# A change to a kernel

A Trainium2 kernel in Tile for eight cores. Each change is traced through the code before it is run; then its result is given, and at the end why.

## The inputs

From the reference program:

~~~python
D_MODEL = 1024
BATCH = 1
SEQ = 512
DEPTH = 2
N_A_LAYERS = DEPTH // 2
N_B_LAYERS = DEPTH - N_A_LAYERS
MEM_LEN = 256
MEM_HEADS = 4
MEM_HEAD_DIM = 64
MEM_W = MEM_HEADS * MEM_HEAD_DIM
MIX_W = D_MODEL
MAIN_W = MIX_W - MEM_W
GLA_HEADS = 4
GLA_DV = MAIN_W // GLA_HEADS
GLA_DK = GLA_DV // 2
GLA_RANK = 16
GLA_GATE_NORM = 16.0
GLA_CHUNK = 16
NSA_HEADS = 12
NSA_GROUPS = 4
NSA_HEAD_DIM = MAIN_W // NSA_HEADS
NSA_REP = NSA_HEADS // NSA_GROUPS
CMP_BLOCK = 32
CMP_STRIDE = 16
CMP_HIDDEN = 128
SEL_BLOCK = 64
SEL_TOPK = 16
WINDOW = 512
Q_BLOCK = 64
REL_BUCKETS = 32
REL_MAX_DIST = 128
FFN_DIM = 2816
CONV_WIDTH = 3
EPS = 1e-6
GLA_SIZES = (GLA_HEADS * GLA_DK, GLA_HEADS * GLA_DK, GLA_HEADS * GLA_DV, GLA_HEADS * GLA_DV, GLA_RANK, MEM_W)
GLA_IN = sum(GLA_SIZES)
NSA_SIZES = (NSA_HEADS * NSA_HEAD_DIM, NSA_HEADS * 3, MEM_W)
NSA_IN = sum(NSA_SIZES)
SHARED_KV_W = 6 * NSA_GROUPS * NSA_HEAD_DIM
kernel_name = 'hybrid_gla_nsa_yoco_trunk'
~~~

The reference program's inputs, by name, type and shape, before any split over the cores:

~~~text
x: bfloat16 [1, 512, 1024]
mem: bfloat16 [1, 256, 1024]
norm_mix: bfloat16 [2, 1024]
norm_mem: bfloat16 [2, 1024]
w_mem_kv: bfloat16 [2, 1024, 512]
w_out: bfloat16 [2, 1024, 1024]
norm_ffn: bfloat16 [2, 1024]
w_up: bfloat16 [2, 1024, 5632]
conv_w: bfloat16 [2, 3, 5632]
conv_b: bfloat16 [2, 5632]
w_down: bfloat16 [2, 2816, 1024]
gla_w_in: bfloat16 [1, 1024, 2576]
gla_w_gate_up: bfloat16 [1, 16, 384]
gla_b_gate: bfloat16 [1, 384]
gla_out_norm: bfloat16 [1, 192]
nsa_w_in: bfloat16 [1, 1024, 1060]
kv_norm: bfloat16 [1024]
w_kv_shared: bfloat16 [1024, 1536]
cmp_pos: bfloat16 [2, 32, 64]
cmp_w1: bfloat16 [2, 2048, 128]
cmp_b1: bfloat16 [2, 128]
cmp_w2: bfloat16 [2, 128, 64]
cmp_b2: bfloat16 [2, 64]
rel_bias: bfloat16 [32, 12]
final_norm: bfloat16 [1024]
~~~

## The kernel

This version passes the check below. Parts that the changes do not touch are left out, as marked.

~~~python
import math
import numpy as np
import ml_dtypes
import concourse.bass as bass
import concourse.tile as tile
from concourse import mybir
BF = mybir.dt.bfloat16
F32 = mybir.dt.float32
F32R = mybir.dt.float32r
I32 = mybir.dt.int32
ACT = mybir.ActivationFunctionType
ALU = mybir.AluOpType
AX = mybir.AxisListType
G8 = [list(range(8))]
EPS = 1e-6
NEG = -1e30
def input_shard_spec():
    return {}
def _bucket(d):
    d = np.maximum(d, 0)
    large = 16 + (
        np.log(np.maximum(d, 1).astype(np.float32) / np.float32(16))
        / np.float32(math.log(128 / 16))
        * np.float32(16)
    ).astype(np.int32)
    large = np.minimum(large, 31)
    return np.where(d < 16, d, large)
def kernel(tc, ins, outs):
# ... lines 29 to 39 left out
    CI, CJ, CM, CO = 0, 128, 256, 320
# ... lines 41 to 57 left out
    toe_d = nc.dram_tensor("toe_scratch", [3, 1024], BF)
# ... lines 59 to 62 left out
    with contextlib.ExitStack() as es:
        W = es.enter_context(tc.sbuf_pool(name="wts", bufs=1))
        A = es.enter_context(tc.sbuf_pool(name="acts", bufs=1))
        PS = es.enter_context(tc.psum_pool(name="ps", bufs=4))
        cur = {}
        def open_pool(name):
            st = contextlib.ExitStack()
            cur["p"] = st.enter_context(tc.sbuf_pool(name=name, bufs=1, reuse_waits="tile"))
            cur["st"] = st
        def close_pool():
            cur["st"].close()
        class _Stage:
            def tile(self, *a, **k):
                return cur["p"].tile(*a, **k)
        L = _Stage()
        def psum(shape, dt=F32, tag="ps", bufs=None):
            kw = {} if bufs is None else {"bufs": bufs}
            return PS.tile(shape, dt, name="psb", tag=tag, **kw)
        def mm(o, l, r, start=True, stop=True):
            nc.tensor.matmul(o, l, r, start=start, stop=stop)
        VD = BF
        VP = BF
        VM = BF
        open_pool("l0")
        ENG = mybir.EngineType
        man = contextlib.ExitStack()
        man.enter_context(tc.manual_schedule(engines={ENG.PE, ENG.DVE, ENG.Activation, ENG.SP}))
        D = nc.sync.dma_start
        DA = nc.scalar.dma_start
        DG = nc.gpsimd.dma_start
        def kview(ap):
            return ap.rearrange("(k p) m -> p k m", p=128)
        xt = [L.tile([128, 1024], BF, name=f"xt{i}") for i in range(4)]
        for i in range(2):
            D(out=xt[i][:], in_=ins["x"][0, i * 128 : (i + 1) * 128, :])
        cst = W.tile([128, 448], BF, name="cst")
# ... lines 99 to 104 left out
        gv = W.tile([64, 128], BF, name="gv")
# ... lines 106 to 110 left out
        wgl = W.tile([128, 8, 656], BF, name="wgl")
# ... lines 112 to 115 left out
        gup = W.tile([112, 96], BF, name="gup")
        DA(out=gup[96:112, :], in_=ins["gla_w_gate_up"][0, :, bass.ds(hd * 96, 96)])
        vec = W.tile([32, 384], BF, name="vec")
        warm = W.tile([128, 512], BF, name="warm")
# ... lines 120 to 124 left out
        memt = [L.tile([128, 1024], BF, name=f"memt{i}") for i in range(2)]
# ... lines 126 to 128 left out
        wmem = W.tile([128, 8, 256], BF, name="wmem")
# ... lines 130 to 133 left out
        flg = W.tile([128, 4], F32, name="flg")
# ... lines 135 to 143 left out
        xr = L.tile([128, 4, 128], BF, name="xr")
        DG(out=xr[:], in_=ins["x"][0].rearrange("(t p) f -> p t f", p=128)[:, :, bass.ds(pid * 128, 128)])
        tbl = W.tile([33, 3], BF, name="tbl")
        nc.vector.memset(tbl[:], NEG)
        DG(out=tbl[0:32, :], in_=ins["rel_bias"][:, bass.ds(hd * 3, 3)])
        oht = W.tile([33, 1024], BF, name="oht")
        DG(out=oht[:], in_=oh_d[:, :])
        wo = [W.tile([128, 4, 2, 128], BF, name=f"wo{l}") for l in range(2)]
        wup = [W.tile([128, 8, 2, 352], BF, name=f"wup{l}") for l in range(2)]
        wdn = [W.tile([128, 3, 1024], BF, name=f"wdn{l}") for l in range(2)]
        def load_layer(l):
            wol = ins["w_out"][l][:, bass.ds(pid * 128, 128)]
            D(out=wo[l][:, :, 0, :], in_=wol[0:768, :].rearrange("(h p) m -> p h m", p=192)[0:128])
            D(out=wo[l][0:64, :, 1, :], in_=wol[0:768, :].rearrange("(h p) m -> p h m", p=192)[128:192])
            D(out=wo[l][64:128, :, 1, :], in_=wol[768:1024, :].rearrange("(h p) m -> p h m", p=64))
            for a in range(2):
                D(out=wup[l][:, :, a, :], in_=kview(ins["w_up"][l][:, bass.ds(pid * 352 + a * 2816, 352)]))
            D(out=wdn[l][:, 0:2, :], in_=kview(ins["w_down"][l][bass.ds(pid * 352, 256), :]))
            D(out=wdn[l][0:96, 2, :], in_=ins["w_down"][l][bass.ds(pid * 352 + 256, 96), :])
        load_layer(0)
        wqa = W.tile([128, 8, 128], BF, name="wqa")
        wqb = W.tile([128, 8, 128], BF, name="wqb")
        wck = W.tile([128, 8, 128], BF, name="wck")
        wvg = W.tile([128, 8, 73], BF, name="wvg")
        w1 = W.tile([128, 16, 128], BF, name="w1")
        w2 = W.tile([128, 64], BF, name="w2")
        posr = W.tile([32, 64], BF, name="posr")
# ... lines 171 to 182 left out
        def gate(*ts):
            for t_ in ts:
                nc.vector.memset(t_, 0)
        MIX, MEM, FFN, KVN = 0, 16, 32, 48
        epst = W.tile([128, 2], F32, name="epst")
        nc.vector.memset(epst[:, 0:1], 1024 * EPS)
        nc.vector.memset(epst[:, 1:2], 192 * EPS)
        mhalf = W.tile([128, 2], F32, name="mhalf")
        nc.gpsimd.memset(mhalf[:], -0.5)
        onesf = W.tile([96, 512], F32, name="onesf")
        nc.gpsimd.memset(onesf[:], 1.0)
        AT = L.tile([128, 2, 128], VD, name="AT")
        nc.gpsimd.memset(AT[:], 0.0)
        identf = W.tile([128, 128], F32, name="identf")
        nc.gpsimd.tensor_copy(identf[:], ident)
        def row_of(rc, name, bufs=2):
            prb = psum([128, 256], tag="po", bufs=2)
            for t in range(2):
                mm(prb[:, t * 128 : (t + 1) * 128], rc[:, t : t + 1].broadcast_to([128, 128]), identf[:])
            rb = A.tile([128, 256], F32, name=name, tag=name, bufs=bufs)
            nc.vector.tensor_copy(rb[:], prb[:])
            return rb
        def rstd(st, name, bufs=2, row=True):
            xs_ = L.tile([128, 2], F32, name="rs_x", tag="rs_x", bufs=2)
            nc.vector.tensor_reduce(xs_[:], st.rearrange("p s t -> p t s"), AX.X, ALU.add)
            rc = A.tile([128, 2], F32, name=name + "c", tag=name + "c", bufs=bufs)
            xe_ = L.tile([128, 2], F32, name="rs_e", tag="rs_e", bufs=2)
            nc.vector.tensor_scalar(xe_[:], xs_[:], 1024 * EPS, None, ALU.add)
            nc.gpsimd.tensor_tensor(rc[:], xe_[:], mhalf[:], ALU.pow)
            return (row_of(rc[:], name, bufs) if row else None), rc
        xT = [A.tile([128, 8, 130], F32, name=f"xT{i}", tag=f"hT{i}") for i in range(2)]
        xT = [x_[:].bitcast(BF)[:, :, 0:256] for x_ in xT]
        def keep_warm(src, n):
            pw_ = psum([128, 512], tag="po", bufs=2)
            for _ in range(n):
                mm(pw_[:, 0 : src.shape[-1]], src[:, 0:128], src)
        def transpose_in(src, dst, rrs=range(4), on_act=False):
            for rr in rrs:
                pt = psum([128, 2, 256], BF, tag="pt", bufs=2)
                for q in range(2):
                    r = rr * 2 + q
                    for i in range(2):
                        nc.tensor.transpose(pt[:, q, i * 128 : (i + 1) * 128], src[i][:, r * 128 : (r + 1) * 128], ident)
                if rr % 2 == 0 and not on_act:
                    nc.vector.tensor_copy(dst[:, rr * 2 : rr * 2 + 2, :], pt[:])
                else:
                    nc.scalar.copy(dst[:, rr * 2 : rr * 2 + 2, :], pt[:])
        xsq = L.tile([128, 4], F32, name="xsq")
        xjd = L.tile([128, 1024], BF, name="xjd")
        xja = L.tile([128, 1024], BF, name="xja")
        def sumsq_dve(src, dst):
            nc.vector.scalar_tensor_tensor(xjd[:], src, 1.0, src, ALU.mult, ALU.mult, accum_out=dst)
        def sumsq_act(src, dst):
            nc.scalar.activation(xja[:], src, ACT.Square, accum_out=dst)
        def fold(dst, gcol, c=None, e=None):
            if c is None:
                (e or nc.vector).tensor_scalar(dst, dst, gcol, None, ALU.mult)
            else:
                (e or nc.vector).tensor_scalar(dst, dst, gcol, c, ALU.mult, ALU.mult)
        def gmix(r):
            return gT[:, MIX + r : MIX + r + 1]
        def projT(w, h, M, tag="ps"):
            p_ = psum([128, 256], tag=tag)
            for r in range(8):
                mm(p_[0:M, :], w(r), h[:, r, :], r == 0, r == 7)
            return p_
        def act_rsqrt(x, n, out):
            t_ = L.tile([128, n], F32, name="ar_t", tag="ar_t", bufs=2)
            nc.scalar.activation(t_[:], x, ACT.Ln, bias=epst[:, 0:1])
            nc.scalar.activation(out, t_[:], ACT.Exp, scale=-0.5)
        keep_warm(warm[:], 14)
        gfc = W.tile([128, 1], F32, name="gfc")
        gT = W.tile([128, 64], F32, name="gT")
# ... lines 256 to 269 left out
        rcx4 = L.tile([128, 4], F32, name="rcx4")
# ... lines 271 to 275 left out
        rbx = [row_of(rcx[i], f"rb{i}") for i in range(2)]
        klr.append(projT(lambda r: wgl[:, r, 0:112], xT[1], 112))
        lrT = L.tile([112, 512], BF, name="lrT")
        kT0 = L.tile([96, 512], F32, name="kT0")
# ... lines 280 to 284 left out
        vT = W.tile([128, 3, 21], F32, name="vT")
        vT0 = W.tile([128, 2, 2], F32, name="vT0")
# ... lines 287 to 293 left out
        az = L.tile([96, 512], F32, name="az")
        nc.scalar.activation(az[:], zT[:], ACT.Abs, bias=bg)
        mz = L.tile([96, 512], F32, name="mz")
# ... lines 297 to 301 left out
        la = L.tile([96, 512], F32, name="la")
        nc.vector.tensor_tensor(la[:], mz[:], az[:], ALU.subtract)
        Bc = L.tile([96, 512], F32, name="Bc")
        nc.vector.tensor_tensor_scan(Bc[:], onesf[:], la[:], 0.0, ALU.mult, ALU.add)
        vtok = L.tile([128, 4, 192], VD, name="vtok")
        def vproj(t):
            pvv = psum([128, 192])
            for r in range(8):
                mm(pvv[:], xT[t // 2][:, r, (t % 2) * 128 : (t % 2 + 1) * 128], wgl[:, r, 272:464], r == 0, r == 7)
            nc.scalar.mul(vtok[:, t, :], pvv[:], rcx4[:, t : t + 1])
        mT = L.tile([128, 8, 256], BF, name="mT")
        msq = L.tile([128, 2], F32, name="msq")
        rcm = L.tile([128, 2], F32, name="rcm")
# ... lines 315 to 321 left out
        GM = ((0, 128), (128, 64))
        pgt = []
        for c0, M in GM:
            pgt.append(projT(lambda r: wgl[:, r, 464 + c0 : 464 + c0 + M], xT[1], M))
        Bp = L.tile([96, 1], F32, name="Bp", tag="Bp")
        nc.vector.tensor_scalar(Bp[:], Bc[:, 255:256], 1.0 / 16, None, ALU.mult)
        Bo = Bc[:, 256:512].rearrange("p (c t) -> p c t", c=4)
        mid = L.tile([96, 4], F32, name="mid", tag="mid")
        nc.vector.tensor_copy(mid[:], Bo[:, :, 31])
        dl = L.tile([96, 4, 64], F32, name="dl", tag="dl")
        nc.vector.tensor_tensor(dl[:], Bo, mid[:].unsqueeze(2).broadcast_to([96, 4, 64]), ALU.subtract)
        ad = L.tile([96, 4], F32, name="ad", tag="ad")
        nc.vector.tensor_tensor(ad[:, 0:1], mid[:, 0:1], Bc[:, 255:256], ALU.subtract)
        nc.vector.tensor_tensor(ad[:, 1:4], mid[:, 1:4], mid[:, 0:3], ALU.subtract)
        gg, eg = [], []
        for mi, (c0, M) in enumerate(GM):
            gg.append(L.tile([128, 256], F32, name="gg", tag="gg", bufs=2))
            eg.append(L.tile([128, 256], F32, name="eg", tag="eg", bufs=2))
        ko = L.tile([96, 256], F32, name="ko", tag="ko")
        ep = L.tile([96, 256], F32, name="ep", tag="ep")
        en = L.tile([96, 256], F32, name="en", tag="en")
# ... lines 343 to 346 left out
        ae = L.tile([96, 4], F32, name="ae")
        nc.scalar.activation(ae[:], ad[:], ACT.Exp, scale=1.0 / 16)
        sumsq_act(memt[1][:], msq[:, 1:2])
        kd = L.tile([96, 256], VD, name="kd")
        qd = L.tile([96, 256], VD, name="qd")
        kob = L.tile([96, 256], VD, name="kob", tag="kob")
        qs = L.tile([96, 256], F32, name="qs")
# ... lines 354 to 358 left out
        wmql = W.tile([128, 8, 64], BF, name="wmql")
        wkl = W.tile([128, 8, 2, 64], BF, name="wkl")
        def fold_hilo(w, g, lo):
            tw = L.tile([128, 8, 64], F32, name="tmpw", tag="tmpw", bufs=2)
            nc.gpsimd.tensor_tensor(tw[:], w, g.unsqueeze(2).broadcast_to([128, 8, 64]), ALU.mult)
            nc.gpsimd.tensor_copy(w, tw[:])
            nc.gpsimd.tensor_tensor(lo, tw[:], w, ALU.subtract)
# ... lines 366 to 379 left out
        ktok = L.tile([128, 4, 96], VD, name="ktok")
        nc.vector.tensor_copy(ktok[:], ptk[:])
        for mi, (c0, M) in enumerate(GM):
# ... lines 383 to 391 left out
        S0 = L.tile([96, 192], F32, name="S0")
        nc.vector.tensor_scalar(S0[:], sp[:], ae[:, 0:1], None, ALU.mult)
        T = [L.tile([96, 192], F32, name=f"T{c}") for c in range(3)]
        Sb = [L.tile([96, 192], VD, name=f"Sb{c}") for c in range(4)]
# ... lines 396 to 405 left out
        Ac = L.tile([64, 4, 64], F32, name="Ac", tag="Ac")
# ... lines 407 to 411 left out
        sumsq_dve(memt[0][:], msq[:, 0:1])
        pmq = psum([64, 256])
        for r in range(8):
            mm(pmq[:], wgl[:, r, 208:272], xT[1][:, r, :], r == 0, False)
            mm(pmq[:], wmql[:, r, :], xT[1][:, r, :], False, r == 7)
        go = L.tile([128, 2, 256], F32, name="go")
        for mi, (c0, M) in enumerate(GM):
            nc.scalar.activation(eg[mi][0:M, :], gg[mi][0:M, :], ACT.Abs)
            nc.scalar.activation(eg[mi][0:M, :], eg[mi][0:M, :], ACT.Exp, scale=-1.0)
            nc.scalar.activation(eg[mi][0:M, :], eg[mi][0:M, :], ACT.Ln, bias=1.0)
            nc.vector.scalar_tensor_tensor(eg[mi][0:M, :], gg[mi][0:M, :], 0.0, eg[mi][0:M, :], ALU.min, ALU.subtract)
            nc.scalar.activation(eg[mi][0:M, :], eg[mi][0:M, :], ACT.Exp)
        act_rsqrt(msq[:], 2, rcm[:])
        mqT = L.tile([64, 256], VM, name="mqT")
        nc.vector.scalar_tensor_tensor(mqT[:], pmq[:], 0.125, rbx[1][0:64, :], ALU.mult, ALU.mult)
        po = [psum([128, 256], tag="po", bufs=2) for _ in range(2)]
        sq = L.tile([128, 2, 256], BF, name="sq", tag="sqg")
        mine0 = [L.tile([128, 256], BF, name=f"mine0{a}") for a in range(2)]
        for mi, (c0, M) in enumerate(GM):
            for t in range(2):
                mm(po[mi][0:M, t * 128 : (t + 1) * 128], vtok[:, 2 + t, c0 : c0 + M], AT[:, t, :], True, False)
                for c in (2 * t, 2 * t + 1):
                    mm(po[mi][0:M, c * 64 : (c + 1) * 64], Sb[c][:, c0 : c0 + M], qd[:, c * 64 : (c + 1) * 64], False, c % 2 == 1)
            nc.scalar.activation(sq[0:M, mi, :], po[mi][0:M, :], ACT.Square)
        for mi, (c0, M) in enumerate(GM):
            og = L.tile([128, 1], F32, name="og", tag="og", bufs=2)
            nc.vector.tensor_scalar(og[0:M, :], vT0[0:M, mi, 1:2], math.sqrt(192.0), None, ALU.mult)
            nc.vector.scalar_tensor_tensor(go[0:M, mi, :], gg[mi][0:M, :], og[0:M, :], eg[mi][0:M, :], ALU.mult, ALU.mult)
        for mi, (c0, M) in enumerate(GM):
            nc.vector.tensor_tensor(go[0:M, mi, :], po[mi][0:M, :], go[0:M, mi, :], ALU.mult)
        pkm = psum([128, 256])
        for r in range(8):
            mm(pkm[:], wmem[:, r, 0:128], mT[:, r, :], r == 0, False)
            mm(pkm[:], wkl[:, r], mT[:, r, :], False, r == 7)
        pss = psum([128, 256])
        for mi, (c0, M) in enumerate(GM):
            mm(pss[:], ones[0:M, :], sq[0:M, mi, :], mi == 0, mi == 1)
        rbm = row_of(rcm[:], "rbm", 1)
        rsg = L.tile([128, 256], F32, name="rsg", tag="rsg")
        nc.scalar.activation(rsg[:], pss[:], ACT.Ln, bias=epst[:, 1:2])
        nc.scalar.activation(rsg[:], rsg[:], ACT.Exp, scale=-0.5)
        kmT = [A.tile([64, 256], VM, name=f"kmT{l}") for l in range(2)]
        nc.vector.tensor_tensor(kmT[0][:], pkm[0:64, :], rbm[0:64, :], ALU.mult)
        vm = A.tile([128, 2, 128], BF, name="vm")
        def vmem(t):
            pvm = psum([128, 128])
            for r in range(8):
                mm(pvm[:], mT[:, r, t * 128 : (t + 1) * 128], wmem[:, r, 128:256], r == 0, r == 7)
            nc.scalar.mul(vm[:, t, :], pvm[:], rcm[:, t : t + 1])
        vmem(0)
        PTm = L.tile([128, 2, 256], BF, name="PTm", tag="PTm")
        ss, nms, pes, sms = [], [], [], []
        for t in range(2):
            s = psum([128, 256], tag="po", bufs=2)
            mm(s[:], mqT[:, t * 128 : (t + 1) * 128], kmT[0][:])
            ss.append(s)
        nc.vector.tensor_tensor(mine0[0][:], go[:, 0, :], rsg[:], ALU.mult)
        for t in range(2):
            nms.append(L.tile([128, 1], F32, name="nm", tag="nm", bufs=4))
            nc.vector.tensor_reduce(nms[t][:], ss[t][:], AX.X, ALU.max, negate=True)
            pes.append(L.tile([128, 256], BF, name="pe_", tag="pem", bufs=2))
            sms.append(L.tile([128, 1], F32, name="sm", tag="sm", bufs=4))
            nc.scalar.activation(pes[t][:], ss[t][:], ACT.Exp, bias=nms[t][:], accum_out=sms[t][:])
        vmem(1)
        nc.vector.tensor_tensor(mine0[1][0:64, :], go[0:64, 1, :], rsg[0:64, :], ALU.mult)
        ptr = psum([128, 2, 256], BF, tag="pt", bufs=2)
        for t in range(2):
            rc = L.tile([128, 1], F32, name="rc", tag="rc", bufs=4)
            nc.vector.reciprocal(rc[:], sms[t][:])
            pn = L.tile([128, 256], BF, name="pn", tag="pnm", bufs=2)
            nc.vector.tensor_scalar(pn[:], pes[t][:], rc[:], None, ALU.mult)
            for kb in range(2):
                nc.tensor.transpose(ptr[:, kb, t * 128 : (t + 1) * 128], pn[:, kb * 128 : (kb + 1) * 128], ident)
            if t == 0:
                nc.vector.tensor_tensor(kmT[1][:], pkm[64:128, :], rbm[64:128, :], ALU.mult)
        nc.vector.tensor_copy(PTm[:, 0, :], ptr[:, 0, :])
        nc.scalar.copy(PTm[:, 1, :], ptr[:, 1, :])
        om = psum([128, 256], tag="po", bufs=2)
        for kb in range(2):
            mm(om[64:128, :], vm[:, kb, 0:64], PTm[:, kb, :], kb == 0, kb == 1)
        nc.vector.tensor_copy(mine0[1][64:128, :], om[64:128, :])
        pg2 = psum([128, 32], BF)
        nc.tensor.transpose(pg2[:], gv[32:64, :], ident[32:64, 32:64])
        nc.vector.tensor_copy(gT[:, 32:64], pg2[:])
        pv = psum([128, 3, 32], BF)
# ... lines 497 to 500 left out
        resid = [A.tile([128, 256], F32, name=f"resid{h}", tag=f"res{h}", bufs=2) for h in range(2)]
# ... lines 502 to 506 left out
        def exchange(mine_ap, shape, name, stream, tag=None, bufs=1, a2a=False, pool=None, dt=BF):
            ev = (pool or A).tile(shape, dt, name=name, tag=tag or name, bufs=bufs)
            kw = dict(rearrange="R P S F -> S P R F") if a2a else dict(repeat="R p f -> S p R f")
            with tc.collective(replica_groups=G8, shared_outs=[ev[:]], sems=1, stream=stream) as cc:
                (rv,) = cc.sems
                inc = cc.remote_dma_broadcast_einops(ev[:], mine_ap, remote_sem=rv, **kw)
                cc.wait_inc(rv, inc, acquire=[ev[:]])
            return ev
        all0 = [exchange(mine0[a][:], [128, 8, 256], f"all0{a}", "mn"[a], pool=L) for a in range(2)]
        for r in range(8):
            fold(wup[0][:, r], gT[:, FFN + r : FFN + r + 1], 32.0)
        def fold_l1(r):
            gm = gT[:, MIX + 8 + r : MIX + 8 + r + 1]
            gk = gT[:, KVN + r : KVN + r + 1]
            fold(wqa[:, r], gm, 0.125)
            fold(wqb[:, r], gm, 0.125)
            fold(wck[:, r], gk, 32.0)
            fold(wvg[:, r, 0:64], gk, 32.0)
            fold(wvg[:, r, 64:73], gm)
        for r in range(2):
            fold_l1(r)
        dg = [W.tile([128, 9, 128], BF, name=f"dg{l}") for l in range(2)]
        def diags(l):
            for mt in range(3):
                for j in range(3):
                    nc.scalar.mul(dg[l][:, mt * 3 + j, :], ident, vT[:, mt, l * 6 + j * 2 : l * 6 + j * 2 + 1])
        diags(0)
        X = W.tile([128, 544], BF, name="Xc")
# ... lines 535 to 538 left out
        nc.vector.tensor_copy(X[64:128, 511:543], ppos[0:64, :])
        def wout_half_pieces(pw, l, evs, h, start, stop):
            n = 0
            for a in range(2):
                v = evs[a].rearrange("p (g z) f -> p g z f", z=2)
                for g in range(4):
                    mm(pw, wo[l][:, g, a, :], v[:, g, h], start and n == 0, stop and n == 7)
                    n += 1
        def residual_step(psum_in, h, name, outname, last=False, defer=False):
            hf = L.tile([128, 130], F32, name="hb", tag="hb", bufs=2)
            hb = hf[:].bitcast(BF)
            hq = L.tile([128, 256], BF, name="hq", tag="hq", bufs=2)
            if last:
                new = L.tile([128, 256], F32, name="hl", tag="hl", bufs=2)
                nc.vector.tensor_tensor(new[:], psum_in, resid[h][:], ALU.add)
                nc.scalar.activation(hq[:], new[:], ACT.Square)
                nc.vector.tensor_scalar(hb[:, 0:256], new[:], gfc[:, 0:1], 32.0, ALU.mult, ALU.mult)
            else:
                nc.vector.tensor_tensor(hb[:, 0:256], psum_in, resid[h][:], ALU.add)
                nc.scalar.activation(hq[:], hb[:, 0:256], ACT.Square)
            def finish():
                pst = psum([128, 2], tag="po", bufs=2)
                for t in range(2):
                    mm(pst[:, t : t + 1], hq[:, t * 128 : (t + 1) * 128], ones[:, 0:1])
                nc.vector.tensor_copy(hf[:, 128:130], pst[:])
                ho = exchange(hf[:], [128, 8, 130], f"{outname}{h}", f"g{h}", f"hT{h}", dt=F32)
                if not last:
                    new = A.tile([128, 256], F32, name=name, tag=f"res{h}", bufs=2)
                    nc.vector.tensor_tensor(new[:], psum_in, resid[h][:], ALU.add)
                    resid[h] = new
                return ho[:].bitcast(BF)[:, :, 0:256], ho[:, :, 128:130]
            return finish if defer else finish()
        MT = ((0, 128), (128, 128), (256, 96))
        us = {}
        for mt in range(3):
            for a in range(2):
                us[mt, a] = W.tile([128, 514], BF, name=f"u{mt}{a}")
                nc.gpsimd.memset(us[mt, a][:, 0:2], 0)
        def ffn(l, hin, outname, hooks, last_set, KW=22):
# ... lines 578 to 581 left out
            acts = [L.tile([128, 3, 256], BF, name=f"acts{h}", tag=f"acts{h}") for h in range(2)]
            parts = [L.tile([128, 8, 256], BF, name=f"part{h}", tag=f"part{h}") for h in range(2)]
            def up(h, mt, aa=(0, 1)):
                c0, M = MT[mt]
                for a in aa:
                    pu = psum([128, 256])
                    for r in range(8):
                        mm(pu[0:M, :], wup[l][:, r, a, c0 : c0 + M], hts[h][:, r, :], r == 0, r == 7)
                    pus[h, mt, a] = pu
            def ev(h, mt):
                M = MT[mt][1]
                o = 2 + 256 * h
                for a in (0, 1):
                    nc.vector.tensor_tensor(us[mt, a][0:M, o : o + 256], pus[h, mt, a][0:M, :], rbs[h][0:M, :], ALU.mult)
                c2 = L.tile([128, 256], F32, name="c2", tag="c2", bufs=3)
                nc.scalar.activation(
                    c2[0:M, :], us[mt, 1][0:M, o : o + 256], ACT.Identity, bias=vT[0:M, mt, 13 + l * 2 : 14 + l * 2], scale=wc(mt, 2)
                )
                c2s[h, mt] = c2
            def wc(mt, j):
                M = MT[mt][1]
                return vT[0:M, mt, l * 6 + j * 2 + 1 : l * 6 + j * 2 + 2]
            def conv(h, mt):
                M = MT[mt][1]
                o = 2 + 256 * h
                p_ = psum([128, 256], tag="po", bufs=2)
                for j in range(3):
                    mm(p_[0:M, :], dg[l][0:M, mt * 3 + j, 0:M], us[mt, 0][0:M, o - 2 + j : o + 254 + j], j == 0, j == 2)
                sl_ = L.tile([128, 256], BF, name="sl", tag="sl", bufs=3)
                nc.scalar.activation(sl_[0:M, :], p_[0:M, :], ACT.Silu, bias=vT[0:M, mt, 12 + l * 2 : 13 + l * 2])
                sls[h, mt] = sl_
            def cb(h, mt):
                M = MT[mt][1]
                o = 2 + 256 * h
                u = us[mt, 1]
                c1 = L.tile([128, 256], F32, name="c1", tag="c1", bufs=2)
                nc.vector.scalar_tensor_tensor(c1[0:M, :], u[0:M, o - 1 : o + 255], wc(mt, 1), c2s[h, mt][0:M, :], ALU.mult, ALU.add)
                h_ = L.tile([128, 256], BF, name="hc", tag="hc", bufs=2)
                nc.vector.scalar_tensor_tensor(h_[0:M, :], u[0:M, o - 2 : o + 254], wc(mt, 0), c1[0:M, :], ALU.mult, ALU.add)
                nc.vector.tensor_tensor(acts[h][0:M, mt, :], sls[h, mt][0:M, :], h_[0:M, :], ALU.mult)
            def dmm(h, pd, s2, mts):
                for q in range(2):
                    sb = s2 * 2 + q
                    for mt in mts:
                        M = MT[mt][1]
                        mm(pd[:, q, :], wdn[l][0:M, mt, sb * 128 : (sb + 1) * 128], acts[h][0:M, mt, :], mt == 0 and (q == 0 or len(mts) == 3), mt == 2 and (q == 1 or len(mts) == 3))
            def dev(h, pd, s2, on_dve):
                dst = parts[h][:, s2 * 2 : s2 * 2 + 2, :]
                if on_dve:
                    nc.vector.tensor_copy(dst, pd[:])
                else:
                    nc.scalar.copy(dst, pd[:])
            def send(h):
                return exchange(parts[h][:], [128, 8, 256], f"rs{l}{h}", f"r{h}", f"rs{h}", a2a=True, pool=L)
            def fin(h, evx):
                pa = psum([128, 256], tag="po", bufs=2)
                for sb in range(8):
                    mm(pa[:], ident, evx[:, sb, :], sb == 0, sb == 7)
                return residual_step(pa[:], h, f"hf{l}{h}", outname, last=l == 1, defer=True)
# ... lines 641 to 696 left out
        tabs = W.tile([3, 1024], BF, name="tabs")
# ... lines 698 to 702 left out
        NB = 512
        Brev = W.tile([128, 3, NB], BF, name="Brev", tag="wgl")
        toe_ap = toe_d[:, :]
        D(out=Brev[:], in_=bass.AP(toe_ap.tensor, toe_ap.offset, [[1, 128], [1024, 3], [1, NB]]))
        Bcmp = W.tile([128, 3, 640], BF, name="Bcmp", tag="wmem")
# ... lines 708 to 710 left out
        )
        keep_warm(warm[:, 0:256], 8)
        pws = [psum([128, 256]) for h in range(2)]
        for h in range(2):
            wout_half_pieces(pws[h][:], 0, [e_[:] for e_ in all0], h, True, True)
        hT = []
        for h in range(2):
            keep_warm(warm[:, 0:256], 6)
            hT.append(residual_step(pws[h][:], h, f"ha0{h}", "hTa"))
        diags(1)
        keep_warm(warm[:, 0:256], 14)
        nc.scalar.preload_act_table_set("silu_and_others")
        close_pool()
        open_pool("f0")
        NLE = "exp_and_others"
        def load_ffn1():
            gate(wo[1][0:1, 0, 0, 0:1], wo[1][0:1, 0, 1, 0:1], wo[1][64:65, 0, 1, 0:1])
            gate(wup[1][0:1, 0, 0, 0:1], wup[1][0:1, 0, 1, 0:1], wdn[1][0:1, 0, 0:1], wdn[1][0:1, 2, 0:1])
            load_layer(1)
# ... lines 730 to 740 left out
        kT = L.tile([128, 512], BF, name="kT1")
        qT = L.tile([128, 2, 512], BF, name="qT1")
        vt = L.tile([128, 4, 64], BF, name="vt1")
        gl = L.tile([128, 4, 9], F32, name="gl")
        glv = gl[:].rearrange("p t (r k) -> p t r k", k=3)
        gmain = L.tile([128, 4, 3], F32, name="gmain")
        oT01 = [L.tile([128, 256], BF, name=f"oT01{h}") for h in range(2)]
        oT2 = [L.tile([64, 256], BF, name=f"oT2{h}") for h in range(2)]
        mineC = L.tile([128, 2, 256], BF, name="mineC")
        pnc = [L.tile([128, 3, 32], BF, name=f"pnc{t}") for t in range(2)]
        for t in range(2):
            nc.gpsimd.memset(pnc[t][:], 0)
        chb = L.tile([128, 32], BF, name="chb", tag="chb")
        nc.gpsimd.memset(chb[:], 0)
        def pk(h):
            return projT(lambda r: wck[:, r, :], hts1[h], 128)
        def pk_ev(h, pck):
            hs = slice(h * 256, h * 256 + 256)
            nc.vector.tensor_tensor(kT[64:128, hs], pck[64:128, :], rb1[h][64:128, :], ALU.mult)
            nc.scalar.copy(kT[0:64, hs], kT[64:128, hs])
            nc.vector.tensor_tensor(X[0:64, hs], pck[0:64, :], rb1[h][0:64, :], ALU.mult)
            if h == 0:
                nc.scalar.copy(X[64:128, 0:255], X[0:64, 1:256])
            else:
                nc.scalar.copy(X[64:128, 255:511], X[0:64, 256:512])
        def pq_(h):
            p_ = psum([128, 2, 256])
            for a, w_ in enumerate((wqa, wqb)):
                for r in range(8):
                    mm(p_[:, a, :], w_[:, r, :], hts1[h][:, r, :], r == 0, r == 7)
            return p_
        def pq_ev(h, p_):
            hs = slice(h * 256, h * 256 + 256)
            nc.vector.tensor_tensor(qT[:, :, hs], p_[:], rb1[h][:].unsqueeze(1).broadcast_to([128, 2, 256]), ALU.mult)
        def pv_(h):
            p_ = psum([128, 2, 73], tag="po", bufs=2)
            for t in range(2):
                for r in range(8):
                    mm(p_[:, t, :], hts1[h][:, r, t * 128 : (t + 1) * 128], wvg[:, r, :], r == 0, r == 7)
            return p_
        def pv_ev(h, p_):
            ts_ = slice(2 * h, 2 * h + 2)
            for t in range(2):
                nc.scalar.mul(gl[:, 2 * h + t, :], p_[:, t, 64:73], rc1[h][:, t : t + 1])
            nc.scalar.activation(gl[:, ts_], gl[:, ts_], ACT.Exp, scale=-1.0)
            for t in range(2):
                nc.scalar.mul(vt[:, 2 * h + t, :], p_[:, t, 0:64], rc1[h][:, t : t + 1])
            nc.vector.tensor_scalar(gl[:, ts_], gl[:, ts_], 1.0, None, ALU.add)
            nc.vector.reciprocal(gl[:, ts_], gl[:, ts_])
            gtmp = L.tile([128, 2, 3], F32, name="gtmp", tag="gtmp", bufs=2)
            nc.vector.tensor_scalar(gtmp[:], glv[:, ts_, :, 2], flg[:, 0:1], None, ALU.mult)
            nc.vector.scalar_tensor_tensor(gmain[:, ts_], glv[:, ts_, :, 1], flg[:, 1:2], gtmp[:], ALU.mult, ALU.add)
        pvs = {}
        class Unit:
            W = 0
            def S(u):
                u.s = psum([128, 512])
                u.scores(u.s)
            def mx(u):
                u.nm = L.tile([128, 1], F32, name="nm", tag="nm", bufs=6)
                nc.vector.tensor_reduce(u.nm[:], u.s[:, 0 : u.W], AX.X, ALU.max, negate=True)
            def ex(u):
                u.sm = L.tile([128, 1], F32, name="sm", tag="sm", bufs=6)
                u.pe = L.tile([128, 512], BF, name="pex", tag="pex", bufs=5)
                nc.scalar.activation(u.pe[:, 0 : u.W], u.s[:, 0 : u.W], ACT.Exp, bias=u.nm[:], accum_out=u.sm[:])
            def pn_(u):
                rc = L.tile([128, 1], F32, name="rc", tag="rc", bufs=4)
                nc.vector.reciprocal(rc[:], u.sm[:])
                u.pn = L.tile([128, 512], BF, name="pnx", tag="pnx", bufs=4)
                if u.gain is None:
                    nc.vector.tensor_scalar(u.pn[:, 0 : u.W], u.pe[:, 0 : u.W], rc[:], None, ALU.mult)
                else:
                    nc.vector.tensor_scalar(u.pn[:, 0 : u.W], u.pe[:, 0 : u.W], rc[:], u.gain, ALU.mult, ALU.mult)
            def T(u):
                u.pt = psum([128, 512], BF, tag="pt", bufs=2)
                for kb in range(u.W // 128):
                    nc.tensor.transpose(u.pt[:, kb * 128 : (kb + 1) * 128], u.pn[:, kb * 128 : (kb + 1) * 128], ident)
            def cp(u):
                u.PT = L.tile([128, 512], BF, name="PT", tag="PT", bufs=3)
                nc.scalar.copy(u.PT[:, 0 : u.W], u.pt[:, 0 : u.W])
        class Main(Unit):
            def __init__(u, r, qi):
                u.r, u.qi, u.W = r, qi, (qi + 1) * 128
                u.gain = gmain[:, qi, r : r + 1]
                u.pb = 64 * (r % 2)
            def scores(u, s_):
                r, qi, Wd, pb = u.r, u.qi, u.W, u.pb
                mm(s_[:, 0:Wd], qT[pb : pb + 64, r // 2, qi * 128 : (qi + 1) * 128], kT[pb : pb + 64, 0:Wd], True, False)
                mm(s_[:, 0:Wd], exch, Brev[:, r, (3 - qi) * 128 : (3 - qi) * 128 + Wd], False, True)
            def pv(u):
                if u.r != 1:
                    pvs[u.qi] = psum([128, 128], tag="po", bufs=2)
                p_ = u.p = pvs[u.qi]
                for kb in range(u.qi + 1):
                    mm(p_[u.pb : u.pb + 64, :], vt[:, kb, :], u.PT[:, kb * 128 : (kb + 1) * 128], kb == 0, kb == u.qi)
            def ev(u):
                h = u.qi // 2
                sl = slice((u.qi % 2) * 128, (u.qi % 2) * 128 + 128)
                if u.r == 1:
                    nc.scalar.copy(oT01[h][:, sl], u.p[:])
                elif u.r == 2:
                    nc.vector.tensor_copy(oT2[h][:, sl], u.p[0:64, :])
        class Mem(Unit):
            def __init__(u, t):
                u.t, u.W, u.gain = t, 256, None
            def scores(u, s_):
                mm(s_[:, 0:256], mq1[:, u.t * 128 : (u.t + 1) * 128], kmT[1][:])
            def pv(u):
                u.om = psum([128, 128], tag="po", bufs=2)
                for kb in range(2):
                    mm(u.om[64:128, :], vm[:, kb, 64:128], u.PT[:, kb * 128 : (kb + 1) * 128], kb == 0, kb == 1)
            def ev(u):
                nc.vector.tensor_copy(mineC[64:128, 1, u.t * 128 : (u.t + 1) * 128], u.om[64:128, :])
        class Cmp(Unit):
            def __init__(u, t):
                u.t = t
            def S(u):
                u.s = psum([128, 3, 32])
                for r in range(3):
                    mm(u.s[:, r, 0:31], qoc[:, r, u.t * 128 : (u.t + 1) * 128], kc2[:, 0, 0:31], True, False)
                    off = 159 - 128 * u.t
                    mm(u.s[:, r, 0:31], exch, Bcmp[:, r, off : off + 481 : 16], False, True)
            def mx(u):
                nm = L.tile([128, 3], F32, name="nmc", tag="nmc", bufs=2)
                nc.vector.tensor_reduce(nm[:], u.s[:, :, 0:31], AX.X, ALU.max)
                u.sc = L.tile([128, 3, 31], F32, name="scc", tag="scc", bufs=2)
                nc.vector.tensor_tensor(u.sc[:], u.s[:, :, 0:31], nm[:].unsqueeze(2).broadcast_to([128, 3, 31]), ALU.subtract)
            def ex(u):
                u.pe = L.tile([128, 3, 31], F32, name="pec", tag="pec", bufs=2)
                nc.scalar.activation(u.pe[:], u.sc[:], ACT.Exp)
            def pn_(u):
                sm = L.tile([128, 3], F32, name="smc", tag="smc", bufs=2)
                nc.vector.tensor_reduce(sm[:], u.pe[:], AX.X, ALU.add)
                rc = L.tile([128, 3], F32, name="rcc", tag="rcc", bufs=2)
                nc.vector.reciprocal(rc[:], sm[:])
                nc.vector.tensor_tensor(rc[:], rc[:], gown[:, u.t, :], ALU.mult)
                nc.vector.tensor_tensor(pnc[u.t][:, :, 0:31], u.pe[:], rc[:].unsqueeze(2).broadcast_to([128, 3, 31]), ALU.mult)
            def T(u):
                u.pt = psum([96, 128], BF, tag="pt", bufs=2)
                nc.tensor.transpose(u.pt[:], pnc[u.t][:].rearrange("p r i -> p (r i)"), ident)
            def cp(u):
                u.PT = L.tile([96, 128], BF, name="PTc", tag="PTc", bufs=2)
                nc.scalar.copy(u.PT[:], u.pt[:])
            def pv(u):
                u.po = [psum([128, 128], tag="po", bufs=2) for _ in range(2)]
                for r in range(3):
                    pb = 64 * (r % 2)
                    mm(u.po[r // 2][pb : pb + 64, :], vc3[32 * r : 32 * r + 32, :], u.PT[32 * r : 32 * r + 32, :])
            def ev(u):
                sl = slice(u.t * 128, (u.t + 1) * 128)
                nc.scalar.copy(mineC[:, 0, sl], u.po[0][:])
                nc.vector.tensor_copy(mineC[0:64, 1, sl], u.po[1][0:64, :])
        units = [Main(0, 0), Main(1, 0), Main(0, 1), Main(1, 1), Main(2, 0), Main(2, 1)]
        units += [Main(r, qi) for qi in (2, 3) for r in range(2)]
        units += [Mem(0), Mem(1), Main(2, 2), Cmp(0), Cmp(1), Main(2, 3)]
        LAG = (("mx", 1), ("S", 0), ("ex", 1), ("pn_", 3), ("T", 3), ("ev", 5), ("cp", 4), ("pv", 4))
        def step(k):
            for nm_, lag in LAG:
                if 0 <= k - lag < len(units):
                    getattr(units[k - lag], nm_)()
        gown = L.tile([128, 2, 3], F32, name="gown")
        gtm2 = L.tile([128, 2, 3], F32, name="gtm2", tag="gtm2")
        qoc = L.tile([64, 3, 256], BF, name="qoc")
        mq1 = L.tile([64, 256], VM, name="mq1")
        b1 = L.tile([128, 1], F32, name="b1", tag="b1")
        ch = L.tile([128, 31], F32, name="ch", tag="ch")
        ce = L.tile([128, 31], F32, name="ce", tag="ce")
        cmine = L.tile([64, 32], BF, name="cmine")
        kc2 = L.tile([64, 2, 32], BF, name="kc2")
        vrep = L.tile([64, 3, 32], BF, name="vrep")
        vc3 = L.tile([96, 64], BF, name="vc3")
        ex = {}
        def cmlp1():
            pc = psum([128, 33], tag="po", bufs=2)
            for m_ in range(16):
                mm(pc[:], w1[:, m_, :], X[:, 2 * m_ : 2 * m_ + 513 : 16], m_ == 0, m_ == 15)
            nc.vector.tensor_scalar(b1[:], pc[:, 32:33], vT[:, 0, 18:19], None, ALU.add)
            nc.vector.tensor_scalar(ch[:], pc[:, 0:31], b1[:], None, ALU.add)
            nc.scalar.activation(ce[:], ch[:], ACT.Exp, scale=-1.0)
        def cmlp2():
            nc.vector.tensor_scalar(ce[:], ce[:], 1.0, None, ALU.add)
            nc.vector.reciprocal(ce[:], ce[:])
            nc.vector.tensor_tensor(chb[:, 0:31], ch[:], ce[:], ALU.mult)
        def cmlp3():
            pc2 = psum([64, 32], tag="po", bufs=2)
            mm(pc2[:], w2[:], chb[:])
            nc.vector.tensor_scalar(cmine[:], pc2[:], vT[0:64, 0, 19:20], None, ALU.add)
            ex["call"] = exchange(cmine[:], [64, 8, 32], "call", "c", pool=L)
        own_s = bass.ds(z * 256, 256)
        def own():
            nc.vector.tensor_copy(mq1[:], qT[64:128, 1, own_s])
            nc.scalar.copy(qoc[:, 0, :], qT[0:64, 0, own_s])
            nc.gpsimd.tensor_scalar(gtm2[:], glv[:, 2:4, :, 0], flg[:, 0:1], None, ALU.mult)
            nc.gpsimd.tensor_scalar(gown[:], glv[:, 0:2, :, 0], flg[:, 1:2], None, ALU.mult)
            nc.gpsimd.tensor_tensor(gown[:], gown[:], gtm2[:], ALU.add)
            for t in range(2):
                nc.gpsimd.tensor_scalar(gown[:, t, :], gown[:, t, :], flg[:, 2 + t : 3 + t], None, ALU.mult)
        def own2():
            nc.scalar.copy(qoc[:, 2, :], qT[0:64, 1, own_s])
            nc.vector.tensor_copy(qoc[:, 1, :], qT[64:128, 0, own_s])
        def cprep():
            nc.vector.tensor_copy(kc2[:], ex["call"][:, bass.ds(hd * 2, 2), :])
            nc.vector.tensor_copy(vrep[:], kc2[:, 1, :].unsqueeze(1).broadcast_to([64, 3, 32]))
            pvc = psum([96, 64], BF, tag="pt", bufs=2)
            nc.tensor.transpose(pvc[:], vrep[:].rearrange("p r i -> p (r i)"), ident[0:64, 0:64])
            nc.vector.tensor_copy(vc3[:], pvc[:])
        def ex01(h):
            ex["a", h] = exchange(oT01[h][:], [128, 8, 256], f"e01{h}", "mo"[h], pool=L)
        def ex2(h):
            ex["b", h] = exchange(oT2[h][:], [64, 8, 256], f"e2{h}", "np"[h], pool=L)
        def exC():
            ex["c"] = exchange(mineC[:].rearrange("p a f -> p (a f)"), [128, 8, 512], "eC", "q", pool=L)
        p0 = pk(0)
# ... lines 954 to 973 left out
        hooks = {5: cmlp2, 6: cmlp3, 7: own, 8: own2, 9: lambda: ex01(0), 10: lambda: ex2(0), 12: cprep, 14: lambda: ex01(1), 19: exC}
        for k in range(5, len(units) + 5):
            step(k)
            if k in hooks:
                hooks[k]()
        ex2(1)
        for r in range(8):
            fold(wup[1][:, r], gT[:, FFN + 8 + r : FFN + 8 + r + 1], 32.0)
        nc.scalar.preload_act_table_set("silu_and_others")
        keep_warm(warm[:, 0:256], 8)
        hT = []
        pws = [psum([128, 256]) for h in range(2)]
        for h in range(2):
            for s_ in range(8):
                mm(pws[h][:], wo[1][:, s_ // 2, 0, :], ex["a", h][:, s_, :], s_ == 0, False)
        for s_ in range(8):
            mm(pws[0][:], wo[1][0:64, s_ // 2, 1, :], ex["b", 0][:, s_, :], False, False)
        eC = ex["c"]
        for h in range(2):
            wout_half_pieces(pws[h][:], 1, [eC[:, :, a * 256 : a * 256 + 256] for a in range(2)], h, False, h == 0)
            if h == 1:
                for s_ in range(8):
                    mm(pws[1][:], wo[1][0:64, s_ // 2, 1, :], ex["b", 1][:, s_, :], False, s_ == 7)
        for h in range(2):
            keep_warm(warm[:, 0:256], 6)
            hT.append(residual_step(pws[h][:], h, f"ha1{h}", "hTc"))
        keep_warm(warm[:, 0:256], 12)
        close_pool()
        open_pool("f1")
        h0, fin1, kw = ffn(1, hT, "hTd", (nop, nop, nop), None)
        d1 = fin1()
        rcf = [rstd(h0[1], "rcf0", 1, row=False)[1]]
        kw(6)
        h1 = d1()
        for h in range(2):
# ... lines 1009 to 1011 left out
            for t in range(2):
# ... lines 1013 to 1015 left out
                fo = L.tile([128, 1024], BF, name="fo", tag="fo", bufs=4)
# ... lines 1017 to 1025 left out
~~~

## The check

Each version is built for the chip and then run in the instruction-level simulator with its race detector on. The run must end, and the outputs must be finite and agree with the reference within bounds. A version can fail by a data race, a semaphore race, a deadlock, NaN or inf, wrong values, a read of memory that it has not written, or a refusal by the build. The simulator fills memory that was never written with NaN and refuses most reads of bytes that still belong to an earlier tile. Tile gives a tile its slot at its first write; tiles of one tag take their slots in the order in which the code first writes them, while other ready work may be reordered; a deadlock over slots is found when the kernel is built.

## Change 1, to the kernel above

~~~diff
--- before.py
+++ after.py
@@ -195,8 +195,8 @@
         nc.gpsimd.memset(AT[:], 0.0)
         identf = W.tile([128, 128], F32, name="identf")
         nc.gpsimd.tensor_copy(identf[:], ident)
-        def row_of(rc, name, bufs=2):
-            prb = psum([128, 256], tag="po", bufs=2)
+        def row_of(rc, name, bufs=2, tag="po"):
+            prb = psum([128, 256], tag=tag, bufs=2)
             for t in range(2):
                 mm(prb[:, t * 128 : (t + 1) * 128], rc[:, t : t + 1].broadcast_to([128, 128]), identf[:])
             rb = A.tile([128, 256], F32, name=name, tag=name, bufs=bufs)
@@ -415,15 +415,18 @@
             mm(pmq[:], wgl[:, r, 208:272], xT[1][:, r, :], r == 0, False)
             mm(pmq[:], wmql[:, r, :], xT[1][:, r, :], False, r == 7)
         go = L.tile([128, 2, 256], F32, name="go")
-        for mi, (c0, M) in enumerate(GM):
-            nc.scalar.activation(eg[mi][0:M, :], gg[mi][0:M, :], ACT.Abs)
-            nc.scalar.activation(eg[mi][0:M, :], eg[mi][0:M, :], ACT.Exp, scale=-1.0)
+        def eg_a(mi, M):
+            nc.vector.scalar_tensor_tensor(eg[mi][0:M, :], gg[mi][0:M, :], -1.0, gg[mi][0:M, :], ALU.mult, ALU.min)
+            nc.scalar.activation(eg[mi][0:M, :], eg[mi][0:M, :], ACT.Exp)
             nc.scalar.activation(eg[mi][0:M, :], eg[mi][0:M, :], ACT.Ln, bias=1.0)
+        def eg_b(mi, M):
             nc.vector.scalar_tensor_tensor(eg[mi][0:M, :], gg[mi][0:M, :], 0.0, eg[mi][0:M, :], ALU.min, ALU.subtract)
             nc.scalar.activation(eg[mi][0:M, :], eg[mi][0:M, :], ACT.Exp)
+        mqT = L.tile([64, 256], VM, name="mqT")
+        eg_a(0, 128)
+        nc.vector.scalar_tensor_tensor(mqT[:], pmq[:], 0.125, rbx[1][0:64, :], ALU.mult, ALU.mult)
         act_rsqrt(msq[:], 2, rcm[:])
-        mqT = L.tile([64, 256], VM, name="mqT")
-        nc.vector.scalar_tensor_tensor(mqT[:], pmq[:], 0.125, rbx[1][0:64, :], ALU.mult, ALU.mult)
+        eg_b(0, 128)
         po = [psum([128, 256], tag="po", bufs=2) for _ in range(2)]
         sq = L.tile([128, 2, 256], BF, name="sq", tag="sqg")
         mine0 = [L.tile([128, 256], BF, name=f"mine0{a}") for a in range(2)]
@@ -433,25 +436,28 @@
                 for c in (2 * t, 2 * t + 1):
                     mm(po[mi][0:M, c * 64 : (c + 1) * 64], Sb[c][:, c0 : c0 + M], qd[:, c * 64 : (c + 1) * 64], False, c % 2 == 1)
             nc.scalar.activation(sq[0:M, mi, :], po[mi][0:M, :], ACT.Square)
-        for mi, (c0, M) in enumerate(GM):
+        eg_a(1, 64)
+        eg_b(1, 64)
+        def go_(mi, M):
             og = L.tile([128, 1], F32, name="og", tag="og", bufs=2)
             nc.vector.tensor_scalar(og[0:M, :], vT0[0:M, mi, 1:2], math.sqrt(192.0), None, ALU.mult)
             nc.vector.scalar_tensor_tensor(go[0:M, mi, :], gg[mi][0:M, :], og[0:M, :], eg[mi][0:M, :], ALU.mult, ALU.mult)
-        for mi, (c0, M) in enumerate(GM):
             nc.vector.tensor_tensor(go[0:M, mi, :], po[mi][0:M, :], go[0:M, mi, :], ALU.mult)
         pkm = psum([128, 256])
         for r in range(8):
             mm(pkm[:], wmem[:, r, 0:128], mT[:, r, :], r == 0, False)
             mm(pkm[:], wkl[:, r], mT[:, r, :], False, r == 7)
+        rbm = row_of(rcm[:], "rbm", 1, "pt")
         pss = psum([128, 256])
         for mi, (c0, M) in enumerate(GM):
             mm(pss[:], ones[0:M, :], sq[0:M, mi, :], mi == 0, mi == 1)
-        rbm = row_of(rcm[:], "rbm", 1)
+        kmT = [A.tile([64, 256], VM, name=f"kmT{l}") for l in range(2)]
+        nc.vector.tensor_tensor(kmT[0][:], pkm[0:64, :], rbm[0:64, :], ALU.mult)
+        go_(0, 128)
+        nc.vector.tensor_tensor(kmT[1][:], pkm[64:128, :], rbm[64:128, :], ALU.mult)
         rsg = L.tile([128, 256], F32, name="rsg", tag="rsg")
         nc.scalar.activation(rsg[:], pss[:], ACT.Ln, bias=epst[:, 1:2])
         nc.scalar.activation(rsg[:], rsg[:], ACT.Exp, scale=-0.5)
-        kmT = [A.tile([64, 256], VM, name=f"kmT{l}") for l in range(2)]
-        nc.vector.tensor_tensor(kmT[0][:], pkm[0:64, :], rbm[0:64, :], ALU.mult)
         vm = A.tile([128, 2, 128], BF, name="vm")
         def vmem(t):
             pvm = psum([128, 128])
@@ -462,17 +468,19 @@
         PTm = L.tile([128, 2, 256], BF, name="PTm", tag="PTm")
         ss, nms, pes, sms = [], [], [], []
         for t in range(2):
-            s = psum([128, 256], tag="po", bufs=2)
+            s = psum([128, 256])
             mm(s[:], mqT[:, t * 128 : (t + 1) * 128], kmT[0][:])
             ss.append(s)
-        nc.vector.tensor_tensor(mine0[0][:], go[:, 0, :], rsg[:], ALU.mult)
         for t in range(2):
             nms.append(L.tile([128, 1], F32, name="nm", tag="nm", bufs=4))
             nc.vector.tensor_reduce(nms[t][:], ss[t][:], AX.X, ALU.max, negate=True)
             pes.append(L.tile([128, 256], BF, name="pe_", tag="pem", bufs=2))
             sms.append(L.tile([128, 1], F32, name="sm", tag="sm", bufs=4))
             nc.scalar.activation(pes[t][:], ss[t][:], ACT.Exp, bias=nms[t][:], accum_out=sms[t][:])
+            if t == 0:
+                nc.vector.tensor_tensor(mine0[0][:], go[:, 0, :], rsg[:], ALU.mult)
         vmem(1)
+        go_(1, 64)
         nc.vector.tensor_tensor(mine0[1][0:64, :], go[0:64, 1, :], rsg[0:64, :], ALU.mult)
         ptr = psum([128, 2, 256], BF, tag="pt", bufs=2)
         for t in range(2):
@@ -482,8 +490,6 @@
             nc.vector.tensor_scalar(pn[:], pes[t][:], rc[:], None, ALU.mult)
             for kb in range(2):
                 nc.tensor.transpose(ptr[:, kb, t * 128 : (t + 1) * 128], pn[:, kb * 128 : (kb + 1) * 128], ident)
-            if t == 0:
-                nc.vector.tensor_tensor(kmT[1][:], pkm[64:128, :], rbm[64:128, :], ALU.mult)
         nc.vector.tensor_copy(PTm[:, 0, :], ptr[:, 0, :])
         nc.scalar.copy(PTm[:, 1, :], ptr[:, 1, :])
         om = psum([128, 256], tag="po", bufs=2)
@@ -711,12 +717,14 @@
         )
         keep_warm(warm[:, 0:256], 8)
         pws = [psum([128, 256]) for h in range(2)]
-        for h in range(2):
-            wout_half_pieces(pws[h][:], 0, [e_[:] for e_ in all0], h, True, True)
         hT = []
-        for h in range(2):
-            keep_warm(warm[:, 0:256], 6)
-            hT.append(residual_step(pws[h][:], h, f"ha0{h}", "hTa"))
+        wout_half_pieces(pws[0][:], 0, [e_[:] for e_ in all0], 0, True, True)
+        f0 = residual_step(pws[0][:], 0, "ha00", "hTa", defer=True)
+        wout_half_pieces(pws[1][:], 0, [e_[:] for e_ in all0], 1, True, True)
+        hT.append(f0())
+        f1 = residual_step(pws[1][:], 1, "ha01", "hTa", defer=True)
+        keep_warm(warm[:, 0:256], 6)
+        hT.append(f1())
         diags(1)
         keep_warm(warm[:, 0:256], 14)
         nc.scalar.preload_act_table_set("silu_and_others")
@@ -892,8 +900,8 @@
                 nc.vector.tensor_copy(mineC[0:64, 1, sl], u.po[1][0:64, :])
         units = [Main(0, 0), Main(1, 0), Main(0, 1), Main(1, 1), Main(2, 0), Main(2, 1)]
         units += [Main(r, qi) for qi in (2, 3) for r in range(2)]
-        units += [Mem(0), Mem(1), Main(2, 2), Cmp(0), Cmp(1), Main(2, 3)]
-        LAG = (("mx", 1), ("S", 0), ("ex", 1), ("pn_", 3), ("T", 3), ("ev", 5), ("cp", 4), ("pv", 4))
+        units += [Mem(0), Cmp(0), Cmp(1), Mem(1), Main(2, 2), Main(2, 3)]
+        LAG = (("mx", 2), ("S", 0), ("ex", 2), ("pn_", 3), ("cp", 5), ("T", 4), ("ev", 7), ("pv", 6))
         def step(k):
             for nm_, lag in LAG:
                 if 0 <= k - lag < len(units):
@@ -971,8 +979,8 @@
         step(4)
         pv_ev(1, v1)
         cmlp1()
-        hooks = {5: cmlp2, 6: cmlp3, 7: own, 8: own2, 9: lambda: ex01(0), 10: lambda: ex2(0), 12: cprep, 14: lambda: ex01(1), 19: exC}
-        for k in range(5, len(units) + 5):
+        hooks = {5: cmlp2, 6: cmlp3, 7: own, 8: own2, 10: lambda: [ex01(0), cprep()], 12: lambda: ex2(0), 16: lambda: ex01(1), 20: exC}
+        for k in range(5, len(units) + 7):
             step(k)
             if k in hooks:
                 hooks[k]()
@@ -983,20 +991,21 @@
         keep_warm(warm[:, 0:256], 8)
         hT = []
         pws = [psum([128, 256]) for h in range(2)]
+        eC = [ex["c"][:, :, a * 256 : a * 256 + 256] for a in range(2)]
         for h in range(2):
             for s_ in range(8):
                 mm(pws[h][:], wo[1][:, s_ // 2, 0, :], ex["a", h][:, s_, :], s_ == 0, False)
         for s_ in range(8):
             mm(pws[0][:], wo[1][0:64, s_ // 2, 1, :], ex["b", 0][:, s_, :], False, False)
-        eC = ex["c"]
-        for h in range(2):
-            wout_half_pieces(pws[h][:], 1, [eC[:, :, a * 256 : a * 256 + 256] for a in range(2)], h, False, h == 0)
-            if h == 1:
-                for s_ in range(8):
-                    mm(pws[1][:], wo[1][0:64, s_ // 2, 1, :], ex["b", 1][:, s_, :], False, s_ == 7)
-        for h in range(2):
-            keep_warm(warm[:, 0:256], 6)
-            hT.append(residual_step(pws[h][:], h, f"ha1{h}", "hTc"))
+        wout_half_pieces(pws[0][:], 1, eC, 0, False, True)
+        f0 = residual_step(pws[0][:], 0, "ha10", "hTc", defer=True)
+        wout_half_pieces(pws[1][:], 1, eC, 1, False, False)
+        hT.append(f0())
+        for s_ in range(8):
+            mm(pws[1][:], wo[1][0:64, s_ // 2, 1, :], ex["b", 1][:, s_, :], False, s_ == 7)
+        f1 = residual_step(pws[1][:], 1, "ha11", "hTc", defer=True)
+        keep_warm(warm[:, 0:256], 6)
+        hT.append(f1())
         keep_warm(warm[:, 0:256], 12)
         close_pool()
         open_pool("f1")
~~~

### Trace

1. Hunks in order.
   - a. `row_of` gains `tag="po"`.
   - b. The gate math becomes `eg_a`/`eg_b`; `ACT.Abs` gives way to a vector op on `gg`, `eg`; `mqT` moves ahead of `act_rsqrt`.
   - c. `go_` joins three vector ops; `rbm` goes to PSUM tag `pt`; both `kmT` products move up.
   - d. The scores `s` go from tag `po` to `ps`; `mine0[0]` and `go_(1, 64)` move.
   - e. The old `kmT[1]` product is removed.
   - f. Layer 0's residual steps are split with `defer=True`.
   - g. Units are reordered, with new `LAG`, hooks and loop bound.
   - h. The layer 1 output projection is interleaved with deferred residuals; `eC` becomes a list of two views.

2. Gate values. `scalar_tensor_tensor(eg, gg, -1.0, gg, ALU.mult, ALU.min)` gives min(-g, g) = -|g|. `Exp` without a scale gives exp(-|g|), and `Ln` with bias 1.0 gives ln(1+exp(-|g|)). `eg_b` forms min(g,0) minus that, then `Exp`: the sigmoid, as before. For mi=1 every operand is rows 0:64, so no unwritten row is read. Both inputs are the same SBUF tile, so they start in one quadrant; the hang that the Trainium skill's VectorE page gives for inputs starting in different quadrants cannot arise. The writes of `gg` lie in left-out lines; the old block read `gg` at this same place, and the new read is no earlier.

3. Under `manual_schedule`, PE, DVE, Activation and SP keep the written order, so a slot cycle is the main danger. The queues after `pmq`:
   - DVE: eg_a(0), mqT, eg_b(0), eg_a(1), eg_b(1), rbm copy, kmT[0], go_(0), kmT[1], max(0), mine0[0], max(1), go_(1), mine0[1].
   - ACT: Exp, Ln, rcm's Ln and Exp, Exp for eg(0), two Squares, the three for eg(1), rsg twice, vmem(0), two score Exps, vmem(1).
   - PE: po products, pkm, rbm's product, pss, vmem(0), s0, s1, vmem(1).

   Each wait points to something earlier in the written order: eg_b(1) needs ACT's eg_a(1), which sits behind Squares on `po`, and those PE products do not need eg. `rcm` is finished before `row_of(rcm[:], "rbm", 1, "pt")` reads it.

4. Do the PSUM slots close in this stretch? Tag `ps` has four. Order: pmq, pkm, pss, pvm0, s0, s1, pvm1. s0 can reuse pmq's slot, released by mqT. s1 can reuse pkm's, whose last reader is now `kmT[1]`, ahead of max(0) on DVE and not dependent on s1. pvm1 can take pss's, freed by rsg's `Ln`. Had the `kmT[1]` product stayed at its old place, behind max(1) on DVE, s1 could not have reused pkm's slot and would have had to take another of the four, such as pss's.

5. Tag `po`: both slots stay held by `po[0]` and `po[1]` until go_(0) and go_(1). Does anything between claim a third? `rbm` is on `pt`, `s` on `ps`; the next claim is `om`, after go_(1). Tag `pt`: prb is 256 fp32, 1 KiB in a 2 KiB bank; its reader is the copy inside `row_of`, ahead of `ptr`. Closed by `nc.vector.tensor_copy(rb[:], prb[:])`.

6. `go_` reads `eg[mi]`, `og`, `po[mi]`; go_(0) follows eg_b(0), go_(1) follows eg_b(1). `mine0[0]` reads `rsg`, whose ACT writes precede the score Exps, so DVE waiting there between the two maxima is met. `kmT`, `vm` and `PTm` are all defined before use.

7. Layer 0 residual. `residual_step(pws[0][:], 0, ..., defer=True)` queues the add and the Square; PE runs the half-1 products, then `f0()` runs pst, the copy, the exchange and the resid update. pws[0] is held until finish's second add, and pws[1] has its own slot. hb and hq have two slots. `resid[0] = new` does not touch resid[1]. The exchange order g0, g1 is kept.

8. Units by index: 0 M(0,0), 1 M(1,0), 2 M(0,1), 3 M(1,1), 4 M(2,0), 5 M(2,1), 6 M(0,2), 7 M(1,2), 8 M(0,3), 9 M(1,3), 10 Mem0, 11 Cmp0, 12 Cmp1, 13 Mem1, 14 M(2,2), 15 M(2,3). Step k: mx(k-2), S(k), ex(k-2), pn_(k-3), cp(k-5), T(k-4), ev(k-7), pv(k-6). Each unit meets S, mx, ex, pn_, T, cp, pv, ev at u+0, 2, 2, 3, 4, 5, 6, 7, which is a legal order. `range(5, len(units) + 7)` ends at 22 = 15+7, so the last ev runs.

9. Slots of `ps`: at S(k), s(k-2) and s(k-1) are live, three of four with the new one. In left-out lines steps 0 to 4 mix with the second half's projections. Could the longer hold close a cycle? Between steps at most two score tiles are live; with the half-1 `pk` and `pq_` tiles that makes four. A fifth at S(k) waits for ex(k-2), which needs only mx(k-2), queued before S(k). The printed bodies show no cycle; the exact interleaving is unseen.

10. Slots of `po`, two. pv(0) at step 6, then pc2 of `cmlp3`, freed by the cmine add. Unit 2 at step 8 follows ev(1) in that step. Unit 4 at 10 follows ev(1) and ev(3); unit 6 at 12 follows ev(4) at 11; unit 8 at 14 follows ev(5) at 12. Mem0 at 16 follows ev(7) at 14. Cmp0 at 17 takes both: ev(9) ran at 16 and ev(10) runs at 17 before pv. Cmp1 at 18 follows ev(11); Mem1 at 19 follows ev(12). `("ev", 7)` before `("pv", 6)` closes this.

11. Slots of `pt`: cp(k-5) precedes T(k-4), leaving one live. cprep's pvc at step 10 takes the second, and `vc3`'s copy frees it. SBUF rings: pex lives u+2 to u+3 (5 slots), pnx u+3 to u+4 (4), PT u+5 to u+6 (3), PTc two live in 2.

12. Do the hooks come after their writers? mq1 from hook 7, read by Mem0's S at 10. qoc from 7 and 8, kc2 from cprep in hook 10, read by Cmp0's S at 11. vc3 is read at 17, gown at 14. ex01(0) at 10 needs ev(1), ev(3): steps 8 and 10. ex2(0) at 12 needs ev(4), ev(5): 11 and 12. ex01(1) at 16 needs ev(7), ev(9): 14 and 16. exC at 20 needs ev(10..13): 17 to 20. ex2(1), after the loop, needs 21 and 22. In every case `step(k)` runs before the hook. Exchanges are issued in the same order as before, and cprep waits only on `call`, sent at hook 6.

13. Layer 1 output. pws[0]: start at s_==0 over `ex["a"]`, then b, then half pieces with stop True. pws[1]: start, pieces with neither flag, then `ex["b", 1]` with stop at s_==7. `f0()` puts start matmuls between, into pst's own bank; the Trainium skill's PSUM page limits `first_mm` clearing to the bank written, so pws[1]'s partial sum survives. The `ex["b", 1]` exchange is issued before all this, so PE's wait on it depends on nothing queued behind.

14. Nothing found fails. Forecast: a pass. The riskiest new access is Cmp0's read of `kc2` at step 11, closed by `10: lambda: [ex01(0), cprep()]` running in the step before. The residual doubt is the left-out interleaving of steps 0 to 4 with the longer-held `ps` tiles.

Verdict before the run: it passes the check (chance of passing: 87 in 100).

### Result

The version passed the check.

## Why change 1 passed

A near version deadlocked:

~~~text
concourse.bass_interp.DeadlockException: Deadlock detected!
Tile psb_668 (needed by I-669, InstMatmult from kernel.py::82) is waiting for a slot of tag 'po' of pool 'ps' (bufs=2); all of that tag's slots are held by psb_627, psb_628.
If the tiles on a line above must be live at the same time, raise bufs= for their tag or give some of them another tag.
Core 0, ins I-670, InstMatmult from kernel.py::82 deadlocked waiting for instruction I-669, InstMatmult from kernel.py::82 to start in instruction I-670
Core 0, ins I-672, InstTensorCopy from kernel.py::203 deadlocked waiting for instruction I-669, InstMatmult from kernel.py::82 to complete in instruction I-672
[cut]
~~~

From that version to this one:

~~~diff
--- before.py
+++ after.py
@@ -196,6 +196,6 @@
         identf = W.tile([128, 128], F32, name="identf")
         nc.gpsimd.tensor_copy(identf[:], ident)
-        def row_of(rc, name, bufs=2):
-            prb = psum([128, 256], tag="po", bufs=2)
+        def row_of(rc, name, bufs=2, tag="po"):
+            prb = psum([128, 256], tag=tag, bufs=2)
             for t in range(2):
                 mm(prb[:, t * 128 : (t + 1) * 128], rc[:, t : t + 1].broadcast_to([128, 128]), identf[:])
@@ -448,5 +448,5 @@
             mm(pkm[:], wmem[:, r, 0:128], mT[:, r, :], r == 0, False)
             mm(pkm[:], wkl[:, r], mT[:, r, :], False, r == 7)
-        rbm = row_of(rcm[:], "rbm", 1)
+        rbm = row_of(rcm[:], "rbm", 1, "pt")
         pss = psum([128, 256])
         for mi, (c0, M) in enumerate(GM):
@@ -455,4 +455,5 @@
         nc.vector.tensor_tensor(kmT[0][:], pkm[0:64, :], rbm[0:64, :], ALU.mult)
         go_(0, 128)
+        nc.vector.tensor_tensor(kmT[1][:], pkm[64:128, :], rbm[64:128, :], ALU.mult)
         rsg = L.tile([128, 256], F32, name="rsg", tag="rsg")
         nc.scalar.activation(rsg[:], pss[:], ACT.Ln, bias=epst[:, 1:2])
@@ -468,5 +469,5 @@
         ss, nms, pes, sms = [], [], [], []
         for t in range(2):
-            s = psum([128, 256], tag="po", bufs=2)
+            s = psum([128, 256])
             mm(s[:], mqT[:, t * 128 : (t + 1) * 128], kmT[0][:])
             ss.append(s)
@@ -490,6 +491,4 @@
             for kb in range(2):
                 nc.tensor.transpose(ptr[:, kb, t * 128 : (t + 1) * 128], pn[:, kb * 128 : (kb + 1) * 128], ident)
-            if t == 0:
-                nc.vector.tensor_tensor(kmT[1][:], pkm[64:128, :], rbm[64:128, :], ALU.mult)
         nc.vector.tensor_copy(PTm[:, 0, :], ptr[:, 0, :])
         nc.scalar.copy(PTm[:, 1, :], ptr[:, 1, :])
~~~

The place most likely to break is the gate and memory-attention stretch, where `go_` keeps `po[0]` and `po[1]` in both slots of tag `po`: `go_(1, 64)` is written after the score work, so `po[1]` stays held past `rbm` and past both score tiles.

Three lines keep those tiles off `po`: `prb = psum([128, 256], tag=tag, bufs=2)`, `rbm = row_of(rcm[:], "rbm", 1, "pt")` and `s = psum([128, 256])`.

The near version still had `rbm = row_of(rcm[:], "rbm", 1)` and `s = psum([128, 256], tag="po", bufs=2)`. Its message says that psb_668 waits for a slot of `po`, both held by psb_627 and psb_628. Tiles and instructions share one count in the message, so these two were made with no instruction between them, as `po[0]` and `po[1]` are. Counting on from there through `sq`, `mine0`, the `po` products and Squares, the second `eg` half and `pkm` with its 16 matmuls gives 668 for `rbm`'s `prb`. Its two matmuls are I-669 and I-670, and I-672, from kernel.py::203, is the copy in `row_of`. That copy stands before `go_(0, 128)` on the vector queue, so the release lies behind the waiter.

The message does not name the score tiles or `kmT[1]`. Moving the scores to `ps` puts two more tiles on its four slots, and the earlier `kmT[1]` product frees `pkm` sooner, so that a later tile can take its place.

In the kernel before the change both `go` products stood before `rbm`, so `po` was free. The deciding rule, slots per tag under a fixed order, comes from the message and the code.

On a chip. No chip run of this version is shown, and a pass in the simulator leaves that open.

The trace in hindsight. The forecast was right. Step 5 decided it: it names `po[0]` and `po[1]` as holders until `go_(0, 128)` and `go_(1, 64)`, and finds `rbm` and `s` on other tags.

Step 10 is true but leaves units out. Main(0, 0) and Main(1, 0) share one tile, so unit 1 takes no slot at 7. Unit 5 takes one at 11, after `ev(4)`, and units 14 and 15 take theirs at 20 and 21, after `ev(13)` and `ev(14)`.

The pass settles step 9's doubt about the left-out steps 0 to 4.

To carry over. When a change delays the last reader of PSUM tiles under a manual schedule, list every tile of the same tag first written between, and, where no other slot of the tag can come free, check that no such tile's reader stands ahead of the delayed release on its engine.
